# A change to a kernel

A Trainium2 kernel in Tile. Each change is traced through the code before it is run; then its result is given, and at the end why.

## The inputs

From the reference program:

~~~python
D_MODEL = 1024
BATCH = 1
SEQ = 512
DEPTH = 2
N_MIXERS = 3
GLA_HEADS = 4
GLA_DK = D_MODEL // 2 // GLA_HEADS
GLA_DV = D_MODEL // GLA_HEADS
GLA_RANK = 16
GLA_NORMALIZER = 16.0
GLA_CHUNK = 64
GLA_IN = 2 * GLA_HEADS * GLA_DK + 2 * GLA_HEADS * GLA_DV + GLA_RANK
GDN_HEADS = 8
GDN_DK = D_MODEL // GDN_HEADS
GDN_DV = D_MODEL // GDN_HEADS
GDN_CONV = 4
GDN_CHUNK = 64
GDN_CONV_CH = 2 * GDN_HEADS * GDN_DK + GDN_HEADS * GDN_DV
GDN_IN = GDN_CONV_CH + GDN_HEADS * GDN_DV + 2 * GDN_HEADS
SG_WIDTH = D_MODEL
SG_GROUPS = 8
SG_CHUNK = 128
D_FF = ((8 * D_MODEL // 3 + 127) // 128) * 128
FFN_CONV = 3
LN_EPS = 1e-5
RMS_EPS = 1e-6
ALPHA = (2 * DEPTH) ** 0.25
BETA = (8 * DEPTH) ** -0.25
N_GLA_LAYERS = len(range(0, DEPTH, N_MIXERS))
N_GDN_LAYERS = len(range(1, DEPTH, N_MIXERS))
N_SGU_LAYERS = len(range(2, DEPTH, N_MIXERS))
kernel_name = "hybrid_gla_gdn_sgu_convffn_deepnorm"
~~~

The reference program's inputs, by name, type and shape:

~~~text
x: float32 [1, 512, 1024]
gla_w_in: float32 [1, 1024, 3088]
gla_w_gk2: float32 [1, 16, 512]
gla_b_gk: float32 [1, 512]
gla_norm_w: float32 [1, 256]
gla_w_out: float32 [1, 1024, 1024]
gdn_w_in: float32 [1, 1024, 4112]
gdn_conv_w: float32 [1, 4, 3072]
gdn_a_log: float32 [1, 8]
gdn_dt_bias: float32 [1, 8]
gdn_norm_w: float32 [1, 128]
gdn_w_out: float32 [1, 1024, 1024]
sg_w_in: float32 [0, 1024, 2048]
sg_ln_g: float32 [0, 1024]
sg_ln_b: float32 [0, 1024]
sg_w_sp: float32 [0, 8, 128, 128]
sg_b_sp: float32 [0, 8, 128]
sg_w_out: float32 [0, 1024, 1024]
ffn_w_in: float32 [2, 1024, 5632]
ffn_conv_w: float32 [2, 3, 5632]
ffn_w_out: float32 [2, 2816, 1024]
ln_g: float32 [2, 2, 1024]
ln_b: float32 [2, 2, 1024]
~~~

## The kernel

This version passes the check below. Parts that the changes do not touch are left out, as marked.

~~~python
from contextlib import ExitStack
import concourse.bass as bass
import concourse.tile as tile
from concourse import mybir
from concourse.masks import make_identity
from concourse._compat import with_exitstack
F32 = mybir.dt.float32
F32R = mybir.dt.float32r
I32 = mybir.dt.int32
U8 = mybir.dt.uint8
AF = mybir.ActivationFunctionType
ALU = mybir.AluOpType
P = 128
D = 1024
S = 512
NTB = S // P
NC = D // P
DFF = 2816
NF = DFF // P
GH = 4
DH = 8
H0 = 32
ALPHA = 4.0 ** 0.25
FORMS = ("a11", "a22", "a12", "w1", "v2", "v3", "v4")
FOLD_ALL = {"b11": ("a11", 0), "t1": ("w1", 2), "t2": ("v2", 0), "b21": ("a12", 1), "t3": ("v3", 0), "b22": ("v4", 2),
            "t4": ("a22", 0)}
FOLD_NEW = {"b11": "b11", "t1": "b12", "t2": "b22", "b21": "b21", "t3": None, "b22": None, "t4": "b21"}
FOLD = [(n, FOLD_NEW[n], *FOLD_ALL[n]) for n in ("b11", "b21", "t1", "t2", "b22", "t3", "t4")]
LN_EPS = 1e-5
RMS_EPS = 1e-6
GLA_SCALE = 128.0 ** -0.5
GDN_SCALE = 128.0 ** -0.5
GROUPS = ((0, 8), (8, 16), (16, 22))
SLOTS = 45
FFN_SLOTS = 6
FOLDED = 6
AHEAD = 2
RAWB = 3
WB = 4
LOOKAHEAD = 2
TAIL = 4
HEADSTART = 4
INV_DELAY = 27.0
CONV_DELAY = 6.0
COLS_DELAY = 64.0
BASE_PACE = 1.8
RESID_DELAY = 24.0
def c4(t):
    return t.rearrange("p (c i) -> p c i", c=4)
def blk(i, n=P):
    return slice(i * n, i * n + n)
class Trunk:
    def __init__(self, ctx, tc):
# ... lines 54 to 57 left out
        ap = ec(tc.tile_pool(name="acts", bufs=1))
        self.xh = ap.tile([P, NC, S], F32R, name="xh", tag="xh")
        self.xl = ap.tile([P, NC, S], F32R, name="xl", tag="xl")
        self.wp = ec(tc.tile_pool(name="wts", bufs=WB))
        self.hp = ec(tc.tile_pool(name="resid", bufs=2 * NTB))
        self.rp = ec(tc.tile_pool(name="raws", bufs=RAWB))
        self.cp = ec(tc.tile_pool(name="const", bufs=1))
        self.sp = ec(tc.tile_pool(name="small", bufs=4))
        self.pp = ec(tc.tile_pool(name="ps", bufs=8, space=bass.MemoryType.PSUM))
        self.dp = ec(tc.tile_pool(name="scratch", bufs=1, space=bass.MemoryType.DRAM))
# ... lines 68 to 93 left out
        self.late = []
# ... lines 95 to 97 left out
    def uid(self, s):
        self.n += 1
        return f"{s}_{self.n}"
    def stage(self, name, slots):
        if self.mp is not None:
            self.mp.release()
        self.mp = self.tc.alloc_tile_pool(name=name, bufs=slots, reuse_waits="tile")
    def resets(self):
        self.reset = self.own([P, S], "reset")
        self.nc.vector.memset(self.reset, 1.0)
        self.nc.vector.memset(c4(self.reset)[:, :, 0:1], 0.0)
    def resid(self, s):
        return self.hp.tile([P, S], F32, name=self.uid(s), tag="h")
    def slot(self, s, dt=F32):
        return self.mp.tile([P, S], dt, name=self.uid(s), tag="slot")
    def room(self, s):
        return self.parts.pop(0) if self.parts else self.slot(s, F32R)
    def psum(self, s):
        return self.pp.tile([P, S], F32, name=self.uid(s), tag="bank")
    def small(self, shape, s, dt=F32, bufs=None):
        return self.sp.tile(shape, dt, name=self.uid(s), tag=s, bufs=bufs)
    def own(self, shape, s, dt=F32):
        return self.mp.tile(shape, dt, name=self.uid(s), tag=s, bufs=1)
    def keep(self, shape, s, dt=F32):
        return self.cp.tile(shape, dt, name=self.uid(s), tag=s)
    def spawn(self, gen, delay=0.0):
        self.tasks.append([self.clk + delay, gen])
    def set(self, name, delay=0.0):
        self.flags[name] = self.clk + delay
    def is_set(self, name):
        return name in self.flags and self.flags[name] <= self.clk
    def until(self, name):
        while not self.is_set(name):
            yield 0.4
    def pump(self):
        for t in list(self.tasks):
            if t[0] <= self.clk:
                try:
                    t[0] = self.clk + next(t[1])
                except StopIteration:
                    self.tasks.remove(t)
    def idle(self):
        self.clk = max(self.clk + 0.1, min(t[0] for t in self.tasks))
        self.pump()
    def wait(self, *names):
        while not all(self.is_set(x) for x in names):
            if not self.tasks:
                self.clk += 0.5
            else:
                self.idle()
    def drain(self):
        while self.tasks:
            self.idle()
    def mm(self, out, a, b, start=True, stop=True, joined=False):
        n = 1
        for d in b.shape[1:]:
            n *= d
        self.clk += n * (0.00045 if b.dtype == F32R else 0.00175)
        t = self.nc.tensor.matmul(out, a, b, start=start, stop=stop, skip_group_check=joined)
        if self.pin:
            self.tc.keep_in_program_order(t)
        if n == S:
            self.wide = t
        elif self.block is not None:
            self.behind(t, self.block)
            self.block = None
        return t
    def vec(self, cost, ready=0.0):
        self.dve = max(self.dve, self.clk + 0.2, ready) + cost
        return self.dve
    def tr(self, out, a, n=P):
        self.clk += 0.11
        t = self.nc.tensor.transpose(out, a, self.ident[:n, :n])
        if self.pin:
            self.tc.keep_in_program_order(t)
    def tr4(self, out, a):
        for j in range(4):
            self.tr(out[:, blk(j)], a[:, blk(j)])
    def mm4(self, out, a, b):
        for j in range(4):
            self.mm(out[:, blk(j)], a[:, blk(j)], b[:, blk(j)])
    def block_turn(self, apart):
        while self.clk < self.next_block:
            yield self.next_block - self.clk
        self.next_block = self.clk + apart
        self.block = self.wide
    def plan_fm(self, w, col):
        self.plan.append(("fm", w, col))
    def plan_tm(self, w, row, n, col, slots=False):
        self.plan.append(("tm", w, row, n, col, slots))
    def plan_rep(self, w, col):
        self.plan.append(("rep", w, col))
    def plan_pad(self, pieces):
        self.plan.append(("pad", pieces))
    def plan_out(self, w, row, n, tail=0):
        npair = (n + 1) // 2
        for hf in range(2):
            for cp in range(npair):
                self.plan_tm(w, row + 2 * cp * P, min(2, n - 2 * cp), hf * S, hf == 1 and cp >= npair - tail)
    def plan_fold(self, w, f0, f1):
        group = {"w": w, "f0": f0, "m": (f1 - f0) // 2}
        for name, quarter, _, _ in FOLD:
            for i in range(0, group["m"], 2):
                self.plan.append(("fold", group, name, quarter, i))
    @staticmethod
    def in_slots(item):
        return item[0] == "tm" and item[5]
    def issue(self, item):
# ... lines 206 to 210 left out
        raw = self.rp.tile([P, 1024], F32, name=self.uid("raw"), tag="raw")
# ... lines 212 to 242 left out
        wh = self.wp.tile([P, 1024], F32R, name=self.uid("wh"), tag="wh")
        wl = self.wp.tile([P, 1024], F32R, name=self.uid("wl"), tag="wl")
# ... lines 245 to 254 left out
    def issue_rep(self, w, col):
        nc = self.nc
        raw = self.rp.tile([P, 1024], F32, name=self.uid("raw"), tag="raw")
        r3 = raw[:, :P].rearrange("p (c f) -> p c f", c=NC)
        nc.sync.dma_start(r3, w[:, col:col + 16].rearrange("(c p) f -> p c f", p=P))
        self.held += 1
        wt = self.wp.tile([P, 1024], F32R, name=self.uid("wh"), tag="wh").rearrange("p (c f) -> p c f", c=NC)
        w5 = wt[:, :, :96].rearrange("p c (r t f) -> p c r t f", r=3, t=2)
        src = r3.unsqueeze(2).to_broadcast([P, NC, 3, 16])
        self.opening(nc.scalar.copy(w5[:, :, :, 0, :], src),
                     nc.vector.tensor_sub(w5[:, :, :, 1, :], src, w5[:, :, :, 0, :]))
        return wt
    def fold_load(self, group, quarter, i):
        w, m = group["w"], group["m"]
        n = min(2, m - i)
        if quarter == "b21":
            t = self.rp.tile([P, 1024], F32, name=self.uid("raw"), tag="raw")
        else:
            t = self.mp.tile([P, 1024], F32, name=self.uid(quarter), tag="folded", bufs=FOLDED)
        col = (int(quarter[2]) - 1) * S
        rows = w.rearrange("(c p) f -> p c f", p=P)
# ... lines 276 to 279 left out
    def issue_fold(self, group, name, quarter, i):
        nc = self.nc
        n = min(2, group["m"] - i)
        cols = slice(0, n * S)
# ... lines 284 to 290 left out
        wh = self.wp.tile([P, 1024], F32R, name=self.uid("wh"), tag="wh")
        wl = self.wp.tile([P, 1024], F32R, name=self.uid("wl"), tag="wl")
# ... lines 293 to 295 left out
    def prefetch(self):
        while self.issued < min(len(self.plan), self.taken + self.look):
            self.load_ahead(self.issued + 1)
            item = self.plan[self.issued]
            if self.held == WB and not self.in_slots(item):
                break
            self.ready.append(self.issue(item))
            self.issued += 1
        self.load_ahead(self.taken + self.look + AHEAD)
    def load_ahead(self, until):
        self.loaded = max(self.loaded, self.issued)
        while self.loaded < min(len(self.plan), until) and self.plan[self.loaded][0] == "fold":
            _, group, _, quarter, i = self.plan[self.loaded]
            if quarter:
                self.fold_load(group, quarter, i)
            self.loaded += 1
    def weight(self):
        self.taken += 1
        self.prefetch()
        return self.ready.pop(0)
    def spend(self):
        self.held -= 1
        self.prefetch()
    def fm_mms(self, ps, w, lo, hi, late=False):
        o = ps[:, lo:hi]
        if not isinstance(w, list):
# ... lines 322 to 370 left out
    def tm_terms(self, ps, ah, al, wh, wl, first, last, joined=False):
        self.mm(ps, ah, wh, first, False, joined)
        self.mm(ps, ah, wl, False, False, joined)
        self.mm(ps, al, wh, False, last, joined)
    def tm_half(self, a, n, tail, done, slots=False, pieces=1):
        npair = (n + 1) // 2
        ps = [[self.psum("tm") for _ in range(pieces if tb == NTB - 1 else 1)] for tb in range(NTB)]
        def terms(tb, cp, w, piece=None):
            for i in range(len(ps[tb])) if piece is None else (piece,):
                cols = blk(i, S // len(ps[tb]))
                for j in range(min(2, n - 2 * cp)):
                    c = 2 * cp + j
                    self.tm_terms(ps[tb][i][:, cols], *a(c, tb), *(t[:, cols] for t in w[j]), c == 0, c == n - 1)
            self.pump()
        for cp in range(npair - tail):
# ... lines 386 to 401 left out
    def x_tm(self, done):
        a = lambda c, tb: (self.xh[:, c, blk(tb)], self.xl[:, c, blk(tb)])
        self.tm_half(a, NC, 1, done)
    def out_proj(self, a, n, first, final, pieces=1):
        nc = self.nc
        self.st = [None] * NTB
        for hf in range(2):
            def done(tb, ps, piece=None, cols=slice(0, S), hf=hf):
                h, ps = self.h[tb][hf][:, cols], ps[:, cols]
                if first:
                    self.wait(("h", tb, hf))
# ... lines 413 to 430 left out
    def out_rows(self, a, n, final, pieces):
# ... lines 432 to 437 left out
        for tb in range(NTB):
            for hf in range(2):
# ... lines 440 to 446 left out
                for i in range(m):
                    cols = blk(i, S // m)
                    for c in range(n):
                        self.tm_terms(ps[i][:, cols], *a(c, tb), *(t[:, cols] for t in w[c]), c == 0, c == n - 1)
                        if c % 2:
                            self.pump()
                    h = self.h[tb][hf][:, cols]
                    nc.vector.tensor_add(h, h, ps[i][:, cols])
                    nc.vector.bn_stats(self.st[tb][:, hf + i, :], h)
                    self.vec(1.4, self.clk + 0.4)
# ... lines 457 to 459 left out
    def exp_ln_table(self):
        load = self.nc.scalar.preload_act_table_set("natural_log_exp_and_others")
        self.tc.keep_in_program_order(load)
        self.table(load)
    def behind(self, ins, other):
        self.tc.add_manual_dep(
            ins.ins, other.ins.name,
            mybir.DependencyInfo(mybir.DependencyClass.NoSync, mybir.DependencyReason.DATA), reason="order")
    def table(self, ins):
        if self.tabled is not None:
            self.behind(ins, self.tabled)
        self.tabled = ins
    def split_out(self, dst_h, dst_l, src):
        return self.nc.scalar.copy(dst_h, src), self.nc.vector.tensor_sub(dst_l, src, dst_h)
    def opening(self, *parts):
        if self.first is not None:
            for ins, other in zip(parts, self.first):
                self.behind(ins, other)
        self.first = parts
    def rsqrt(self, y, x, n):
        nc = self.nc
        t = self.small([P, n], f"rs_t{n}", bufs=2)
        yi = y.bitcast(I32)
        nc.vector.tensor_single_scalar(yi, x.bitcast(I32), 1, op=ALU.logical_shift_right)
        nc.vector.tensor_scalar(yi, yi, -1.0, float(0x5F3759DF), op0=ALU.mult, op1=ALU.add)
        nc.vector.tensor_scalar_mul(x, x, -0.5)
        for _ in range(3):
            nc.vector.tensor_mul(t, y, x)
            nc.vector.tensor_mul(t, t, y)
            nc.vector.scalar_tensor_tensor(y, t, 1.5, y, ALU.add, ALU.mult)
    def columns(self, specs):
        loads = []
        for i, (rows, n, dst) in enumerate(specs):
            if i % 4 == 0:
                t = self.slot("rows")
            r = t[:, blk(i % 4)]
            self.nc.gpsimd.dma_start(r[:n, :], rows)
            loads.append((r, n, dst))
        yield 4.0 + len(specs)
        ps, at = self.psum("cols"), 0
        for r, n, dst in loads:
            self.tr(ps[:, at:at + n], r[:n, :], n)
# ... lines 502 to 506 left out
    def x_part(self, tb, hf):
        ps = self.psum("xT")
        self.tr4(ps, self.h[tb][hf])
        xs = (slice(None), slice(4 * hf, 4 * hf + 4), blk(tb))
        parts = self.split_out(self.xh[xs], self.xl[xs], c4(ps))
        if hf:
            self.set(("x", tb))
        return parts
    def load_x(self, x):
        nc = self.nc
        self.h = [[self.resid("h") for _ in range(2)] for _ in range(NTB)]
        def load(tb, hf):
            nc.sync.dma_start(self.h[tb][hf], x[blk(tb), blk(hf, S)])
            self.set(("h", tb, hf))
# ... lines 521 to 524 left out
        self.look = 0
        self.tc.keep_in_program_order(nc.scalar.copy(self.warm, self.one))
        ps = self.psum("warm")
        for _ in range(2):
# ... lines 529 to 541 left out
        def between():
            self.opening(*self.x_part(1, 1))
            self.look = 1
            self.prefetch()
            for tb in range(2, NTB):
                for hf in range(2):
                    load(tb, hf)
            self.look = LOOKAHEAD
        self.between = between
        def second():
            for tb in range(2, NTB):
                for hf in range(2):
                    self.last = self.x_part(tb, hf)
                yield 1.2
            for t, row in self.late:
                nc.gpsimd.tensor_copy(t[:, :1], self.xl[:, NC - 1, S - 1:].bitcast(F32))
                nc.gpsimd.dma_start(t, row.partition_broadcast(P))
        self.spawn(second(), 7.0)
    def ln_consts(self, g, b):
        self.lg, self.lb = self.keep([P, 4 * NC], "lg"), self.keep([P, 4 * NC], "lb")
        self.keep([P, 24], "pad")
        self.specs = [(w.rearrange("i j (c p) -> (i j c) p", p=P), 4 * NC, t)
                      for w, t in ((g, self.lg), (b, self.lb))]
    def ln_begin(self, li, g, b):
        self.li = li
        self.gb = None
        self.gb_rows = (g, b)
        for tb in range(NTB):
            self.flags.pop(("x", tb), None)
    def ln_gb(self, room=None):
        if self.gb is None:
            self.gb = []
            for src in self.gb_rows:
                for hf in range(2):
                    t = room.pop(0) if room else self.slot("gb")
                    self.nc.sync.dma_start(t, src[blk(hf, S)].partition_broadcast(P))
                    self.gb.append(t)
        return self.gb
    def sqrt_table(self):
        load = self.nc.scalar.preload_act_table_set("sqrt_and_others")
        self.tc.keep_in_program_order(load)
        self.table(load)
# ... lines 584 to 599 left out
    def ln(self, tb, spill=False):
# ... lines 601 to 611 left out
        for hf in range(2):
# ... lines 613 to 615 left out
            for j in range(4):
                c = li * NC + 4 * hf + j
                nc.scalar.activation(xf[:, blk(j)], ps[:, blk(j)], AF.Identity,
                                     bias=self.lb[:, c:c + 1], scale=self.lg[:, c:c + 1])
            xs = (slice(None), slice(4 * hf, 4 * hf + 4), blk(tb))
            if hf == 0:
                nc.vector.tensor_copy(self.xh[xs], c4(xf))
                self.vec(0.42, self.clk + 1.8)
            else:
                nc.scalar.copy(self.xh[xs], c4(xf))
            nc.vector.tensor_sub(self.xl[xs], c4(xf), self.xh[xs])
            ready = self.vec(0.7, self.clk + (2.6 if hf else 0.0))
        self.set(("x", tb), max(0.1, ready - self.clk))
        yield 0.0
        if spill:
            for hf in range(2):
                nc.gpsimd.dma_start(self.hd[blk(tb), blk(hf, S)], h[hf])
            self.h[tb] = None
            return
# ... lines 635 to 638 left out
        for hf in range(2):
            nc.gpsimd.tensor_mul(h[hf], h[hf], gb[hf])
            nc.gpsimd.tensor_add(h[hf], h[hf], gb[2 + hf])
            self.set(("h", tb, hf))
            yield 5.0
    def ln_out(self, tb, out):
        nc = self.nc
        gb, h = self.ln_gb(), self.h[tb]
        def center(mv):
            for hf in range(2):
                nc.vector.scalar_tensor_tensor(h[hf], h[hf], mv[:, 0:1], gb[hf], ALU.subtract, ALU.mult)
        mv, rs = self.ln_stats(tb, center)
        for hf in range(2):
            m = 2 if tb == 1 and hf else 1
            for i in range(m):
                cols = blk(i, S // m)
                nc.vector.scalar_tensor_tensor(h[hf][:, cols], h[hf][:, cols], rs, gb[2 + hf][:, cols],
                                               ALU.mult, ALU.add)
                (nc.sync, nc.scalar)[i].dma_start(out[blk(tb), hf * S + cols.start:hf * S + cols.stop],
                                                  h[hf][:, cols])
        yield 0.0
    def unspill(self, gb_rows):
# ... lines 661 to 663 left out
        for hf in range(2):
            for tb in range(NTB):
                t = self.resid("h")
                nc.gpsimd.dma_start(t, self.hd[blk(tb), blk(hf, S)])
                self.h[tb][hf] = t
            for i in range(2):
                nc.gpsimd.dma_start(gb[2 * i + hf], gb_rows[i][blk(hf, S)].partition_broadcast(P))
        def affine():
            for hf in range(2):
                for tb in range(NTB):
                    t = self.h[tb][hf]
                    nc.vector.tensor_mul(t, t, gb[hf])
                    nc.vector.tensor_add(t, t, gb[2 + hf])
                    self.set(("h", tb, hf))
                    yield 1.8
        self.spawn(affine(), 9.0)
    def ffn_plan(self, w_in, w_out):
        for f0, f1 in GROUPS:
            for f in range(f0, f1):
                self.plan_fm(w_in, f * P)
                self.plan_fm(w_in, DFF + f * P)
            if f1 < NF:
                self.plan_fold(w_out, f0, f1)
            else:
                for hf in range(2):
                    for f in range(f0, f1, 2):
                        self.plan_tm(w_out, f * P, min(2, f1 - f), hf * S, True)
    def ffn_consts(self, conv_w):
        cw = self.keep([P, 6 * NF], "ffn_cw" + str(len(self.specs)))
        rows = conv_w.rearrange("k (b p) -> (k b) p", p=P)
        n = 4 * NF
        self.specs += [(rows[:n], n, cw[:, :n]), (rows[n:], 2 * NF, cw[:, n:])]
        return cw
    def ffn_conv(self, ps, cw, b, a):
        nc = self.nc
        tap = lambda k: cw[:, k * 2 * NF + b:k * 2 * NF + b + 1]
        nc.scalar.activation(a, ps, AF.Identity, scale=tap(2))
        for d in (1, 2):
            nc.vector.scalar_tensor_tensor(a[:, d:], ps[:, :S - d], tap(2 - d), a[:, d:], ALU.mult, ALU.add)
        return a
    def ffn(self, cw, li, g, b, final, out=False):
        nc = self.nc
        self.stage(f"ffn{li}", FFN_SLOTS)
        fine = lambda: tuple(self.mp.tile([P, 1792], F32R, name=self.uid(n), tag=n, bufs=4) for n in ("fh", "fl"))
        for gi, (f0, f1) in enumerate(GROUPS):
            act, items, forms = {}, [], []
            last = gi == len(GROUPS) - 1
            if last:
                self.parts = [t[:, blk(i, S)] for _ in range(4) for t in fine() for i in range(3)]
                for _ in range(FOLDED):
                    t = self.mp.tile([P, 1024], F32, name=self.uid("b"), tag="folded", bufs=FOLDED)
                    self.parts += [t[:, blk(i, S)].bitcast(F32R) for i in range(2)]
            for f in range(f0, f1):
                def gate(ps, f=f):
                    a = self.ffn_conv(ps, cw, f, self.slot("conv"))
                    nc.scalar.activation(a, a, AF.Gelu)
                    act[f] = a
                def up(ps, f=f, f1=f1):
                    odd = (f - f0) % 2
                    if not odd:
                        t = self.mp.tile([P, 2048], F32, name=self.uid("form"), tag="form", bufs=2)
# ... lines 725 to 742 left out
                def plain(ps, f=f, f1=f1):
                    u = self.ffn_conv(ps, cw, NF + f, self.slot("conv"))
                    nc.vector.tensor_mul(u, u, act.pop(f))
                    t = self.room("gh"), self.room("gl")
                    self.split_out(*t, u)
                    forms.append(t)
                    if f == f1 - 3:
                        self.look = 5
                items += [gate, plain if last else up]
            self.fm_items(items)
            if last:
                self.drain()
                self.ln_begin(li, g, b)
                if out:
                    t = self.mp.tile([P, 2048], F32, name=self.uid("form"), tag="form", bufs=2)
# ... lines 758 to 763 left out
    def folded(self, forms, first):
# ... lines 765 to 784 left out
        for name, _, form, at in FOLD:
            f = FORMS.index(form) * 256
            for i in range(0, m, 2):
                w = self.weight()
                n = min(2, m - i)
                for r in range(2):
                    ps = banks[at][r]
                    for j in range(n):
                        _, fh, fl = forms[i + j]
                        cols = slice(f + r * P, f + r * P + P)
                        begin = name == uses[at][0] and i + j == 0
                        end = i + j == m - 1
                        self.tm_terms(ps, fh[:, cols], fl[:, cols], *w[j], begin, end, True)
                    if i + 2 >= m:
                        update(name, r, ps)
# ... lines 800 to 802 left out
    def split_y(self, y, hf, sg):
        for tb in range(NTB):
            ps = self.psum("yT")
            self.tr4(ps, sg[tb][hf])
            y[tb][hf] = t = self.slot("yh", F32R), self.slot("yl", F32R)
            self.split_out(*t, ps)
            self.set(("y", tb, hf), 1.5)
    def gates(self, nw, width, sg):
        nc = self.nc
        r = S // width
        for hf in range(2):
            def done(tb, ps, hf=hf):
                t = self.slot("sg")
                nc.scalar.activation(t, ps, AF.Silu)
                t3 = t.rearrange("p (r d) -> p r d", r=r)
                nc.vector.tensor_mul(t3, t3, nw.unsqueeze(1).to_broadcast([P, r, width]))
                sg[tb][hf] = t
                self.set(("sg", tb, hf), 2.0)
            self.x_tm(done)
    def gla_plan(self, w_in, w_out):
        for hd in range(GH):
            self.plan_fm(w_in, hd * P)
            self.plan_fm(w_in, 512 + hd * P)
            if hd == 0:
                self.plan_rep(w_in, 3072)
        for base in (1024, 2048):
            for hf in range(2):
                for cp in range(NC // 2):
                    self.plan_tm(w_in, 2 * cp * P, 2, base + hf * S)
        self.plan_out(w_out, 0, NC, TAIL)
    def gla_consts(self, w_gk2, b_gk, norm_w):
        nc = self.nc
        self.gk2 = self.own([96, S], "gk2", F32R)
        def factor():
            raw = self.slot("gk")
            nc.gpsimd.tensor_copy(raw[:, :1], self.xl[:, NC - 1, 255:256].bitcast(F32))
            for i in range(6):
                nc.gpsimd.dma_start(raw[16 * i:16 * i + 16, :], w_gk2)
            yield 8.0
            yield from self.until(("x", NTB - 1))
            self.behind(nc.scalar.copy(self.gk2, raw[:96, :]), self.last[0])
            self.behind(nc.vector.tensor_sub(self.gk2[32:64, :], raw[32:64, :], self.gk2[32:64, :]), self.last[1])
        self.spawn(factor(), 3.0)
        self.gla_nw = self.own([P, 256], "gla_nw")
        self.late.append((self.gla_nw, norm_w))
        mk = self.slot("maskf")
        nc.gpsimd.memset(mk, 1.0)
        m3 = c4(mk)
        nc.gpsimd.affine_select(m3, m3, pattern=[[0, 4], [1, P]], compare_op=ALU.is_ge, fill=0.0,
                                base=0, channel_multiplier=-1)
        nc.gpsimd.memset(m3[0:64, :, 64:128], 0.0)
        self.gla_mask = self.own([P, S], "gla_mask", U8)
        nc.gpsimd.tensor_copy(self.gla_mask, mk)
        self.b_gk = self.own([P, 4], "gla_b")
        self.spawn(self.columns([(b_gk.rearrange("(n p) -> n p", p=P), 4, self.b_gk)]), 12.0)
    def gla(self, li, g, b):
        nc = self.nc
        self.flags = {f: t for f, t in self.flags.items() if f[0] in ("x", "h")}
        q, k, prep = [None] * GH, [None] * GH, [None] * GH
        lr = self.slot("lr", F32R)
        sct = []
        for i in range(2):
            t = self.slot("sc")
            nc.gpsimd.memset(t, 0.0)
            sct.append(t)
        def lr_done(ps):
            self.exp_ln_table()
            nc.scalar.copy(lr[:96, :], ps[:96, :])
            nc.vector.tensor_sub(lr[64:96, :], ps[64:96, :], lr[64:96, :])
            for hd in range(GH):
                self.spawn(prepare(hd), 4.0 + 6.0 * hd)
        def qk_done(ps, hd, which):
            t = self.slot("qk")
            if which == 0:
                nc.scalar.mul(t, ps, GLA_SCALE)
                q[hd] = t
            else:
                nc.scalar.copy(t, ps)
                k[hd] = t
                self.set(("qk", hd), 1.0)
        def prepare(hd):
            ps = self.psum("z")
            self.mm(ps, self.gk2[:, blk(hd)], lr[:96, :])
            z, na = self.slot("z"), self.slot("na")
            nc.scalar.activation(z, ps, AF.Identity, bias=self.b_gk[:, hd:hd + 1])
            nc.vector.scalar_tensor_tensor(na, z, -1.0, z, ALU.mult, ALU.min)
            nc.scalar.activation(na, na, AF.Exp)
            nc.scalar.activation(na, na, AF.Ln, bias=self.one)
            yield 2.0
            nc.vector.scalar_tensor_tensor(z, z, 0.0, na, ALU.min, ALU.subtract)
            bc = self.slot("bc")
            nc.vector.tensor_tensor_scan(bc, self.reset, z, 0.0, ALU.mult, ALU.add)
            b8 = bc.rearrange("p (c i) -> p c i", c=8)
            b4 = c4(bc)
            sc = 1.0 / 16.0
            e2 = self.slot("e2")
# ... lines 899 to 902 left out
            nc.scalar.activation(e2, e2, AF.Exp, scale=-sc)
            yield 2.0
            e4 = self.slot("e4")
            nc.vector.tensor_sub(c4(e4), b4[:, :, 127:128].to_broadcast([P, 4, P]), b4)
            nc.scalar.activation(e4, e4, AF.Exp, scale=sc)
            e5 = self.slot("e5")
            e54 = c4(e5)
            be = b4[:, :, 63:64].to_broadcast([P, 4, 64])
            nc.vector.tensor_sub(e54[:, :, 0:64], be, b4[:, :, 0:64])
            nc.vector.tensor_sub(e54[:, :, 64:128], b4[:, :, 64:128], be)
            nc.scalar.activation(e5, e5, AF.Exp, scale=sc)
            nc.scalar.activation(bc, bc, AF.Exp, scale=sc)
            dec = self.small([P, 4], "dec")
            yield from self.until(("qk", hd))
            nc.vector.tensor_copy(dec, b4[:, :, 127])
            nc.vector.tensor_mul(e1, e1, q[hd])
            nc.vector.tensor_mul(e2, e2, k[hd])
            yield 2.0
            nc.vector.tensor_mul(e4, e4, k[hd])
            nc.vector.tensor_mul(e54[:, :, 0:64], e54[:, :, 0:64], c4(k[hd])[:, :, 0:64])
            nc.vector.tensor_mul(e54[:, :, 64:128], e54[:, :, 64:128], c4(q[hd])[:, :, 64:128])
            yield 2.0
            nc.vector.tensor_mul(bc, bc, q[hd])
            prep[hd] = (e1, e2, bc, e4, e5, dec)
            q[hd] = k[hd] = None
            self.set(("prep", hd), 2.0)
        items = []
        for hd in range(GH):
            for which in range(2):
                items.append(lambda ps, hd=hd, which=which: qk_done(ps, hd, which))
        items.insert(2, lr_done)
        self.fm_items(items)
        self.pin = False
        v = [[None, None] for _ in range(NTB)]
        ss = self.own([P, GH, 4], "gla_ss")
        rr = self.own([P, GH, 4], "gla_rr")
        o = [None] * GH
        sg = [[None, None] for _ in range(NTB)]
        y = [[None, None] for _ in range(NTB)]
        def core(hd):
            yield from self.until(("prep", hd))
            if hd > 0:
                yield from self.until(("scores", hd - 1))
            qe, ke, qd, kd, cx, dec = prep[hd]
            pa = self.psum("sa")
            self.mm4(pa, ke, qe)
            scr = sct[hd % 2]
            if hd > 1:
                yield from self.until(("core", hd - 2))
            nc.vector.copy_predicated(scr, self.gla_mask, pa)
            px = self.psum("sx")
            for ck in range(4):
                late = slice(ck * P + 64, ck * P + P)
                self.mm(px[:64, late], cx[:, ck * P:ck * P + 64], cx[:, late])
            nc.scalar.copy(c4(scr)[:64, :, 64:128], c4(px)[:64, :, 64:128])
            pk = self.psum("kt")
            self.tr4(pk, kd)
            kt = self.slot("kt")
            nc.scalar.copy(kt, pk)
            self.set(("scores", hd))
            yield 2.0
            vh, v0 = hd // 2, (hd % 2) * 256
            yield from self.until(("v", 3, vh))
            if hd > 0:
                yield from self.until(("outs", hd - 1))
            vv = [v[ck][vh][:, v0:v0 + 256] for ck in range(4)]
            st, o[hd] = ([self.slot(s), self.slot(s)] for s in ("state", "o"))
            half = lambda t, ck: t[ck // 2][:, blk(ck % 2, 256)]
            pd = [self.psum("ds") for _ in range(2)]
            for ck in range(3):
                self.mm(half(pd, ck), kt[:, blk(ck)], vv[ck])
            for ck in range(3):
                if ck == 0:
                    nc.vector.tensor_copy(half(st, ck), half(pd, ck))
                else:
                    nc.vector.scalar_tensor_tensor(half(st, ck), half(st, ck - 1), dec[:, ck:ck + 1], half(pd, ck),
                                                   ALU.mult, ALU.add)
            yield 1.2
            self.set(("outs", hd))
            po = [self.psum("o") for _ in range(2)]
            for ck in range(4):
                self.mm(half(po, ck), scr[:, blk(ck)], vv[ck], True, ck == 0)
                if ck > 0:
                    self.mm(half(po, ck), qd[:, blk(ck)], half(st, ck - 1), False, True)
            for i in range(2):
                nc.scalar.copy(o[hd][i], po[i])
            for ck in range(4):
                nc.scalar.activation(half(po, ck), half(po, ck), AF.Square, accum_out=ss[:, hd, ck:ck + 1])
            yield 1.0
            prep[hd] = None
            x = self.small([P, 4], "gla_x")
            nc.vector.tensor_scalar(x, ss[:, hd, :], 1.0 / 256.0, RMS_EPS, op0=ALU.mult, op1=ALU.add)
            self.rsqrt(rr[:, hd, :], x, 4)
            self.set(("core", hd), 1.0)
        def finish(hf):
            for tb in range(NTB):
                yield from self.until(("sg", tb, hf))
            for hd in (2 * hf, 2 * hf + 1):
                yield from self.until(("core", hd))
            for tb in range(NTB):
# ... lines 1003 to 1011 left out
        for hf in range(2):
            def v_done(tb, ps, hf=hf):
                v[tb][hf] = t = self.slot("v")
                nc.scalar.copy(t, ps)
                self.set(("v", tb, hf), 2.4)
            self.x_tm(v_done)
# ... lines 1018 to 1021 left out
    def mixer_out(self, y, li, g, b, final=None):
        self.ln_begin(li, g, b)
        def a(c, tb):
            hf = c // 4
            self.wait(("y", tb, hf))
            return tuple(t[:, blk(c % 4)] for t in y[tb][hf])
        self.out_proj(a, NC, True, self.ln)
    def gdn_plan(self, w_in, w_out):
        for hd in range(DH):
            if hd == HEADSTART:
                self.plan_pad([(w_in, 4096, 8, 0), (w_in, 4104, 8, H0)])
            self.plan_fm(w_in, 1024 + hd * P)
        for base in (2048, 0):
            for hd in range(DH):
                self.plan_fm(w_in, base + hd * P)
        for hf in range(2):
            for cp in range(NC // 2):
                self.plan_tm(w_in, 2 * cp * P, 2, 3072 + hf * S)
        self.plan_out(w_out, 0, NC, TAIL)
    def gdn_consts(self, conv_w, a_log, dt_bias, norm_w):
        nc = self.nc
        self.gdn_cw = self.keep([P, 96], "gdn_cw")
        self.specs.append((conv_w.rearrange("k (b p) -> (k b) p", p=P), 96, self.gdn_cw))
        self.gdn_nw = self.keep([P, P], "gdn_nw")
        self.late.append((self.gdn_nw, norm_w))
        self.gdn_al = self.keep([P, 2], "gdn_al")
        nc.gpsimd.dma_start(self.gdn_al[H0:H0 + 8, 0:1], a_log.unsqueeze(1))
        nc.gpsimd.dma_start(self.gdn_al[H0:H0 + 8, 1:2], dt_bias.unsqueeze(1))
    def gdn_conv(self, ps, b, a):
        nc = self.nc
        tap = lambda k: self.gdn_cw[:, k * 24 + b:k * 24 + b + 1]
        nc.scalar.activation(a, ps, AF.Identity, scale=tap(3))
        for d in (1, 2, 3):
            self.conv = nc.vector.scalar_tensor_tensor(a[:, d:], ps[:, :S - d], tap(3 - d), a[:, d:],
                                                       ALU.mult, ALU.add)
        self.table(nc.scalar.activation(a, a, AF.Silu))
        return a
    def gdn(self, li, g, b):
# ... lines 1060 to 1062 left out
        self.resets()
        hs = slice(H0, H0 + 8)
        al = self.gdn_al
        spilled = self.gb_rows
# ... lines 1067 to 1074 left out
        ba = self.slot("ba")
        nc.gpsimd.memset(ba[:64, :], 0.0)
        def ba_done(ps):
            self.exp_ln_table()
# ... lines 1079 to 1088 left out
            nc.vector.tensor_tensor_scan(ba[hs, :], self.reset[hs, :], z[hs, :], 0.0, ALU.mult, ALU.add)
            nc.gpsimd.dma_start(self.drow, ba[hs, :])
            self.spawn(decays(), 12.0)
        def decays():
            for hd in range(DH):
                pj[hd] = dt = self.slot("dt")
                nc.gpsimd.dma_start(dt, self.drow[hd].partition_broadcast(P))
            ps = self.psum("bat")
            for ck in range(4):
# ... lines 1098 to 1110 left out
            for hd in range(DH):
                dt = pj[hd]
                self.table(nc.scalar.activation(dt, dt, AF.Exp))
                nc.vector.tensor_copy(ebl[:, hd, :], c4(dt)[:, :, 127])
                self.set(("dt", hd), 0.6 * hd + 1.0)
            self.table(nc.scalar.activation(eb, bh, AF.Exp))
# ... lines 1117 to 1119 left out
        def squares(which, hd):
            for i in (hd, hd + 1):
                pt = self.psum("qkT")
                self.tr4(pt, (q, k)[which][i])
                for ck in range(4):
                    nc.scalar.activation(pt[:, blk(ck)], pt[:, blk(ck)], AF.Square,
                                         accum_out=ssq[:, which, i, ck:ck + 1])
                self.set(("ssq", which, i))
        def k_done(ps, hd):
            k[hd] = self.gdn_conv(ps, 8 + hd, self.resid("conv"))
            if hd % 2:
                self.spawn(k_task(hd - 1), CONV_DELAY)
                self.spawn(k_task(hd), CONV_DELAY)
        def q_done(ps, hd):
            q[hd] = self.gdn_conv(ps, hd, self.slot("conv"))
            if hd % 2:
                self.spawn(q_task(hd - 1), CONV_DELAY)
        def k_task(hd):
# ... lines 1138 to 1146 left out
            pg = self.psum("pg")
            self.mm4(pg, t, t)
            am[hd] = a = self.slot("am")
            for ck in range(4):
                nc.vector.scalar_tensor_tensor(a[:, blk(ck)], pg[:, blk(ck)], bn[:, hd, ck:ck + 1],
                                               pj[hd][:, blk(ck)], ALU.mult, ALU.mult)
            for qq in range(4):
                r = blk(qq, 32)
                u = hd // 4 * 64 + qq * 16 + hd % 4 * 4
                (nc.gpsimd, nc.sync)[qq % 2].dma_start(self.dblk[u:u + 4].rearrange("c j i -> j c i"), c4(a)[r, :, r])
            self.set(("am", hd), 2.0)
        def q_task(hd):
            squares(0, hd)
            for i in (hd, hd + 1):
                yield from self.until(("am", i))
            for i in (hd, hd + 1):
                pq = self.psum("pq")
                self.mm4(pq, k[i], q[i])
                nc.vector.tensor_mul(pj[i], pj[i], pq)
                nc.gpsimd.affine_select(c4(pj[i]), c4(pj[i]), pattern=[[0, 4], [1, P]], compare_op=ALU.is_ge,
                                        fill=0.0, base=0, channel_multiplier=-1)
                self.set(("pj", i), 2.0)
        tt = self.mp.tile([P, 2 * S], F32, name=self.uid("tt"), tag="tt", bufs=1)
        m2 = self.mp.tile([P, 2 * S], F32, name=self.uid("m2"), tag="m2", bufs=1)
        t3 = tt.rearrange("p (i c) -> p i c", i=32)
        m3 = m2.rearrange("p (j i) -> p j i", j=32)
        nc.gpsimd.memset(tt, 0.0)
        nc.gpsimd.memset(tt[:, 0:1024:33], 1.0)
        def base():
            for hd in range(DH):
# ... lines 1177 to 1180 left out
            tmp = self.mp.tile([P, 256], F32, name=self.uid("tmp"), tag="tmp", bufs=1)
            for j in range(31):
                n, m = 31 - j, j + 1
                tv = tmp[:, :n * m].rearrange("p (i c) -> p i c", i=n)
                nc.vector.tensor_tensor(tv, m3[:, j, j + 1:].unsqueeze(2).to_broadcast([P, n, m]),
                                        t3[:, j, :m].unsqueeze(1).to_broadcast([P, n, m]), ALU.mult)
                nc.vector.tensor_add(t3[:, j + 1:, :m], t3[:, j + 1:, :m], tv)
# ... lines 1188 to 1192 left out
            for pair in range(4):
                t = self.slot("T")
                t8 = t.rearrange("p (u i) -> p u i", u=8)
                nc.gpsimd.memset(t8[:32, :, 32:], 0.0)
                for hd in (2 * pair, 2 * pair + 1):
                    rm[hd] = self.slot("rm")
                    nc.gpsimd.memset(rm[hd], 0.0)
                for qq in range(4):
                    rw = blk(qq, 32)
# ... lines 1202 to 1205 left out
                    for i in range(2):
                        (nc.sync, nc.gpsimd)[qq % 2].dma_start(
                            c4(rm[2 * pair + i])[rw, :, rw],
                            self.dinv[u + 4 * i:u + 4 * i + 4].rearrange("c j i -> j c i"))
                self.spawn(inverse(pair, t8), INV_DELAY)
                yield 4.5
        def inverse(pair, t8):
            heads = [(i, 2 * pair + i, ck, 4 * i + ck) for i in range(2) for ck in range(4)]
            a, r = ([c4(t[2 * pair + i]) for i in range(2)] for t in (am, rm))
            yield from self.block_turn(1.8)
            vs = self.slot("V")
            low, up = slice(0, 32), slice(32, 64)
            pv = [self.psum("V") for _ in range(2)]
            for i, hd, ck, u in heads:
                for n, o in enumerate((0, 64)):
                    m = slice(o + 32, o + 64)
                    self.mm(pv[n][m, blk(u, 32)], a[i][o:o + 32, ck, m], t8[o:o + 32, u, low])
            nc.scalar.copy(vs[up, :256], pv[0][up, :256])
            nc.vector.tensor_copy(vs[96:, :256], pv[1][96:, :256])
            yield 2.4
            yield from self.block_turn(3.0)
            pr = [self.psum("R") for _ in range(2)]
            for i, hd, ck, u in heads:
                self.mm(pr[0][up, blk(u, 32)], r[i][up, ck, up], vs[up, blk(u, 32)])
                for n, o in ((1, 64), (0, 0)):
                    m = slice(o + 32, o + 64)
                    self.mm(pr[n][o:o + 32, blk(u, 32)], vs[m, blk(u, 32)], r[i][m, ck, m])
            nc.scalar.copy(t8[up, :, low], pr[0][up, :256].rearrange("p (u i) -> p u i", u=8))
            for n, o in enumerate((0, 64)):
                for i in range(2):
# ... lines 1236 to 1240 left out
            for i, hd, ck, u in heads:
                self.mm(pv[64:, blk(u, 64)], a[i][:64, ck, 64:], t8[:64, u, :])
            nc.scalar.copy(vs[64:, :], pv[64:, :])
            yield 2.4
            yield from self.block_turn(1.8)
            pr = self.psum("R")
            for i, hd, ck, u in heads:
                self.mm(pr[:64, blk(u, 64)], vs[64:, blk(u, 64)], r[i][64:, ck, 64:])
            for i in range(2):
                nc.vector.tensor_copy(r[i][:64, :, 64:], pr[:64, blk(i, 256)].rearrange("p (c i) -> p c i", c=4))
# ... lines 1251 to 1255 left out
        def v_done(ps, hd):
            vc[hd % 2] = self.gdn_conv(ps, 16 + hd, self.slot("conv"))
            if hd % 2:
                self.spawn(v_task(list(vc), hd - 1), 2 * CONV_DELAY)
        def norms(which, to):
            for hd in range(DH):
                yield from self.until(("ssq", which, hd))
            yield 2.0
            x = self.small([P, 32], "gd_x")
            nc.vector.tensor_scalar_add(x, ssq[:, which].rearrange("p h c -> p (h c)"), RMS_EPS)
            y = to.rearrange("p h c -> p (h c)")
            self.rsqrt(y, x, 32)
            if which:
                nc.vector.scalar_tensor_tensor(y, x, -2.0, y, ALU.mult, ALU.mult)
            self.set(("norms", which), 3.0)
# ... lines 1271 to 1288 left out
        def chain(g):
# ... lines 1290 to 1296 left out
            for ck in range(4):
                sl, one = blk(ck), slice(ck, ck + 1)
                vv = yy = v[g][ck]
                if ck > 0:
                    ps = self.psum("ks")
                    for w, hd in heads:
                        self.mm(ps[:, w], k[hd][:, sl], s[:, w])
                    yy = self.slot("yy")
                    for w, hd in heads:
# ... lines 1306 to 1309 left out
                for w, hd in heads:
                    self.mm(ps[:, w], rm[hd][:, sl], yy[:, w])
                vn = self.slot("vn")
                for w, hd in heads:
# ... lines 1314 to 1321 left out
                if ck > 0:
                    ps = self.psum("qs")
                    for w, hd in heads:
                        self.mm(ps[:, w], q[hd][:, sl], s[:, w])
                    for w, hd in heads:
                        nc.vector.tensor_scalar_mul(vv[:, w], ps[:, w], eb[:, hd, one])
                yield 1.4
                if ck < 3:
                    ps = self.psum("s")
                    for w, hd in heads:
                        self.mm(ps[:, w], kd[:, w], vn[:, w])
                    if ck == 0:
                        nc.vector.tensor_copy(s, ps)
# ... lines 1335 to 1339 left out
                for w, hd in heads:
                    self.mm(ps[:, w], pj[hd][:, sl], vn[:, w])
                if ck == 0:
                    nc.vector.tensor_copy(vv, ps)
# ... lines 1344 to 1350 left out
            yield from self.until(("norms", 0))
            hs4 = slice(4 * g, 4 * g + 4)
            x = self.small([P, 16], "gd_x2")
            rs = self.small([P, 16], "gd_rs2")
# ... lines 1355 to 1362 left out
        def finish(hf):
            for tb in range(NTB):
                yield from self.until(("sg", tb, hf))
            yield from self.until(("r2", hf))
            for tb in range(NTB):
                t = sg[tb][hf]
                for hd in range(4 * hf, 4 * hf + 4):
                    w = blk(hd % 4)
                    nc.vector.scalar_tensor_tensor(t[:, w], v[hf][tb][:, w], r2[:, hd, tb:tb + 1], t[:, w],
                                                   ALU.mult, ALU.mult)
            yield 2.4
            self.split_y(y, hf, sg)
# ... lines 1375 to 1379 left out
        for which, to in ((1, rk), (0, rr)):
# ... lines 1381 to 1412 left out
):
# ... lines 1414 to 1418 left out
    t.hd = t.dp.tile([S, D], F32, name="hd", tag="hd")
    t.dblk = t.dp.tile([P, 32, 32], F32, name="dblk", tag="dblk")
    t.drow = t.dp.tile([DH, S], F32, name="drow", tag="drow")
    t.dinv = t.dp.tile([P, 32, 32], F32, name="dinv", tag="dinv")
    t.dinvt = t.dp.tile([P, 32, 32], F32, name="dinvt", tag="dinvt")
# ... lines 1424 to 1435 left out
_INS = ['x', 'gla_w_in', 'gla_w_gk2', 'gla_b_gk', 'gla_norm_w', 'gla_w_out', 'gdn_w_in', 'gdn_conv_w', 'gdn_a_log',
        'gdn_dt_bias', 'gdn_norm_w', 'gdn_w_out', 'ffn_w_in', 'ffn_conv_w', 'ffn_w_out', 'ln_g', 'ln_b']
_OUTS = [((1, 512, 1024), 'float32')]
def kernel(**inputs):
# ... lines 1440 to 1446 left out
    for name in _INS:
        a = _np.ascontiguousarray(inputs[name])
        arrays[f"in_{name}_dram"] = a
        args.append(nc.dram_tensor(f"in_{name}_dram", a.shape, _mybir.dt.from_np(a.dtype), kind="ExternalInput").ap())
    for i, (shape, dtype) in enumerate(_OUTS):
        dt = _mybir.dt.from_np(_np.dtype(dtype))
        args.append(nc.dram_tensor(f"out_{i}_dram", shape, dt, kind="ExternalOutput").ap())
# ... lines 1454 to 1459 left out
~~~

## The check

Each version is built for the chip and then run in the instruction-level simulator with its race detector on. The run must end, and the outputs must be finite and agree with the reference within bounds. A version can fail by a data race, a semaphore race, a deadlock, NaN or inf, wrong values, a read of memory that it has not written, or a refusal by the build. The simulator fills memory that was never written with NaN and refuses most reads of bytes that still belong to an earlier tile. Tile gives a tile its slot at its first write; tiles of one tag take their slots in the order in which the code first writes them, while other ready work may be reordered; a deadlock over slots is found when the kernel is built. The race detector takes semaphore waits and drains, with what follows from them, as order. Queue order serves between TensorE's matmuls and transposes, except in the row-tile case below; on another engine it does not order a compute instruction's write after an earlier compute instruction's read, whatever the distance. It also counts as data races, when nothing orders them, two engines on one PSUM bank and 32-partition quadrant, reads included; two matmuls from different row tiles of one tiling mode into one bank and quadrant; and two Pool instructions in which different Q7 cores both read or both write the same 16 partitions, the cores being counted from each operand's start partition. A wait on an engine's compute instruction covers its earlier compute instructions. Most reads of SBUF or PSUM bytes last written under another tensor's name are refused, padding included.

## Change 1, to the kernel above

~~~diff
--- before.py
+++ after.py
@@ -850,7 +850,6 @@
         m3 = c4(mk)
         nc.gpsimd.affine_select(m3, m3, pattern=[[0, 4], [1, P]], compare_op=ALU.is_ge, fill=0.0,
                                 base=0, channel_multiplier=-1)
-        nc.gpsimd.memset(m3[0:64, :, 64:128], 0.0)
         self.gla_mask = self.own([P, S], "gla_mask", U8)
         nc.gpsimd.tensor_copy(self.gla_mask, mk)
         self.b_gk = self.own([P, 4], "gla_b")
@@ -945,16 +944,15 @@
                 yield from self.until(("scores", hd - 1))
             qe, ke, qd, kd, cx, dec = prep[hd]
             pa = self.psum("sa")
-            self.mm4(pa, ke, qe)
+            for ck in range(4):
+                early, late = blk(2 * ck, 64), blk(2 * ck + 1, 64)
+                self.mm(pa[:64, early], ke[:, early], qe[:, early])
+                self.mm(pa[64:, late], ke[:, late], qe[:, late])
+                self.mm(pa[:64, late], cx[:, early], cx[:, late])
             scr = sct[hd % 2]
             if hd > 1:
                 yield from self.until(("core", hd - 2))
             nc.vector.copy_predicated(scr, self.gla_mask, pa)
-            px = self.psum("sx")
-            for ck in range(4):
-                late = slice(ck * P + 64, ck * P + P)
-                self.mm(px[:64, late], cx[:, ck * P:ck * P + 64], cx[:, late])
-            nc.scalar.copy(c4(scr)[:64, :, 64:128], c4(px)[:64, :, 64:128])
             pk = self.psum("kt")
             self.tr4(pk, kd)
             kt = self.slot("kt")
~~~

### Trace

1. The hunks in order.
- Hunk 1 removes `nc.gpsimd.memset(m3[0:64, :, 64:128], 0.0)`. It touches `mk` (tag "slot") and, through the copy, `self.gla_mask` (U8, [128, 512]).
- Hunk 2a replaces `self.mm4(pa, ke, qe)` with 12 matmuls into 64×64 blocks of `pa` (tag "bank"), reading `ke`, `qe` and `cx`.
- Hunk 2b removes the PSUM tile `px`, its four matmuls and the ScalarE copy into `c4(scr)[:64, :, 64:128]`.

2. The mask. `affine_select` with `pattern=[[0, 4], [1, P]]`, `channel_multiplier=-1` and `is_ge` keeps 1.0 where i − p ≥ 0, with i the column within a 128-chunk. With the memset gone, rows 0:64 × columns 64:128 stay 1, since i ≥ 64 > p. Rows 64:128 × columns 0:64 are 0. The two diagonal blocks are triangular. `affine_select` is now followed directly by `nc.gpsimd.tensor_copy(self.gla_mask, mk)`. Both start at partition 0 over 128 partitions, so each Q7 core reads the partitions it wrote itself.

3. The indices of the new loop.
- ck=0: early 0:64, late 64:128.
- ck=1: early 128:192, late 192:256.
- ck=3: early 384:448, late 448:512.
Per trip the writes are `pa[:64, early]`, `pa[64:, late]` and `pa[:64, late]`. The block `pa[64:, early]` is written on no trip: partitions 64:128 × columns 0:64, 128:192, 256:320 and 384:448. The old `mm4` wrote all 128×128 of each chunk.

4. Operand legality. `ke[:, early]` is K=128, M=64, and the moving operand is [128, 64] fp32. Outputs start at partition 0 or 64 inside one bank. The Trainium skill, "TensorE: Matmul & The Clock Gate", ties the column tile to the output's start partition and allows 0/32/64/96, so both starts are legal. All operands start at SBUF partition 0, which is one row tile, so queue order serves between the 12 matmuls.

5. Written-bits. Every new call uses the defaults `start=True, stop=True`. The Trainium skill, "PSUM — Partial Sum Buffer", says such a matmul clears bits over the bank for its quadrants and leaves data in place. Nothing accumulates here, so the first block survives the third matmul's clear.

6. Values of the masked-in blocks. The diagonal blocks equal the diagonal blocks of `ke[:, blk(j)]` against `qe[:, blk(j)]`. The third matmul has the operands of the removed `px` matmul, `cx[:, ck*P:ck*P+64]` and `cx[:, late]`. The mask now lets that block through to the same place in `scr` that the ScalarE copy filled. The lower-left block of `scr` keeps the 0.0 from `nc.gpsimd.memset(t, 0.0)`. Every selected element has a writer and the old value. `cx` comes from `prep[hd]`, which `until(("prep", hd))` guards before any of these reads.

7. The reader of `pa`. The line `nc.vector.copy_predicated(scr, self.gla_mask, pa)` is unchanged and names the whole tile, [128, 512]. Does its operand cover bytes that no instruction wrote under the name `pa`? By step 3 it does: 64 partitions × 256 columns × 4 bytes = 65,536 bytes. No memset or other write to `pa` stands between `self.psum("sa")` and this read. The mask is 0 there, but it selects what is written to `scr`, and the source access pattern still spans those bytes.

8. What those bytes hold. The pool `ps` has `bufs=8` under one tag, "bank". Before core(0), the code creates 8 "xT" tiles (4 tb × 2 hf), "warm", "cols", the projection banks and "z", which is well over 8. `tr4` in `x_part` fills a whole [128, 512] bank. The slot given to `pa` therefore holds an earlier tile's bytes in the uncovered block, or bytes never written. The check refuses most reads of bytes last written under another tensor's name. This arises at hd=0 and does not depend on the schedule. If the simulator checked only the selected elements, step 6 would give correct output. The Trainium skill does not say how a predicated copy's reads are counted.

9. The removed block. With `px` goes one bank use per head, which eases slot pressure. The ScalarE write to `scr` and its waits go too. `scr` is now written by GpSimd once and by VectorE per head, and read by `self.mm(half(po, ck), scr[:, blk(ck)], ...)`. Tile tracks those accesses, and `until(("core", hd - 2))` still places the rewrite after the earlier head's reads in program order. `pa` has one reader, VectorE, and Tile orders that read after all its matmuls, so the two engines do not meet unordered on the bank.

10. Weighing. Legality, written-bits, values and ordering close in steps 2, 4 to 6 and 9. The one fault is the full-tile read of `pa` over the unwritten lower-left blocks, met at the first `copy_predicated`. The forecast is a refused read of memory that still belongs to an earlier tile. A pass remains possible only if masked-off elements are not counted as read.

Verdict before the run: it reads memory that it has not written, or goes out of bounds (chance of passing: 14 in 100).

### Result

The version read memory that it had not written, or went out of bounds.

~~~text
RuntimeError: Attempt to read data for psum tensor sa_134_751 (id: 28) accessed memory that's potentially conflicting with
  - z_82_524 (line 116, id: 18)
~~~

## Trying a fix

Steps 7 and 8 found this: `sa_134_751` is `pa`, read whole by `copy_predicated`, and `z_82_524` is `prepare`'s earlier bank tile. A repair must write `pa[64:, early]`. Widening the first matmul does that in the same twelve calls.

~~~diff
--- before.py
+++ after.py
@@ -947,5 +947,5 @@
             for ck in range(4):
                 early, late = blk(2 * ck, 64), blk(2 * ck + 1, 64)
-                self.mm(pa[:64, early], ke[:, early], qe[:, early])
+                self.mm(pa[:, early], ke[:, blk(ck)], qe[:, early])
                 self.mm(pa[64:, late], ke[:, late], qe[:, late])
                 self.mm(pa[:64, late], cx[:, early], cx[:, late])
~~~

The widened matmul writes all 128 partitions of each early half, and the other two fill the late half, so all 512 columns are covered. Rows 64:128 of an early half get the product that `mm4` gave, which the mask discards. All operands still span one row tile, and the bank's start flags clear only bits. No tile is added, and the moving columns stay at 768, as before the change. The remaining risk is a shifted schedule from the absent ScalarE copy. Chance of passing: 91 in 100.

The patched version passed the check.

The run confirms that a written `pa[64:, early]` ends the refusal, and that the merged mask and the loss of `px` pass with it; the patched version was not run on a chip. The patch cures the fault. It gives up part of the change: the masked-out lower-left product is computed again. The line that a repair must write `pa[64:, early]` was too strict. Two `copy_predicated` calls, one over rows 0:64 of the early halves and one over all rows of the late halves, would leave the unwritten block unread and keep the narrow matmuls. A VectorE memset of `pa` before the matmuls is another place to mend. The memset was not run.

## Why change 1 failed

The deciding rule comes from the check: most reads of SBUF or PSUM bytes last written under another tensor's name are refused. The run shows that for the simulator the mask does not narrow what `copy_predicated` reads. Before the change `self.mm4(pa, ke, qe)` filled all 128 partitions of every chunk, so the whole-tile read found only the tile's own bytes.

Likely only the checker objects: `self.gla_mask` is 0 over the unwritten block, so the stale bytes are not selected into `scr` (not run on a chip).

The trace in hindsight. The forecast was right, by the real cause. Steps 3 and 7 decided it and hold. Step 8's count of earlier bank tiles rested partly on left-out lines of `fm_items`; the message settles that the slot had an earlier owner. The result also settles the doubt of steps 8 and 10: the simulator counts masked-off source elements of `copy_predicated` as read. The patched version keeps the mask and two of the three new matmuls per chunk, and widens the other, which bears out steps 2 and 4 to 6 in the simulator.

To carry over. When a change narrows matmul outputs to sub-blocks of a PSUM tile, list the blocks left unwritten and compare them with the full access pattern of every reader. A `copy_predicated` counts for the checker as reading its whole source, even where the mask is 0.
